# A change to a kernel

A Trainium2 kernel in Tile for eight cores. Each change is traced through the code before it is run; then its result is given, and at the end why.

## The inputs

From the reference program:

~~~python
D_MODEL = 1024
BATCH = 1
SEQ = 2048
DEPTH = 1
MIX_W = D_MODEL
POOL_W = MIX_W // 2
POOL_GROUPS = 4
POOL_GC = POOL_W // POOL_GROUPS
POOL_WINDOWS = (2, 4, 8, 16)
RWKV_C = MIX_W - POOL_W
HEAD_N = 64
N_HEAD = RWKV_C // HEAD_N
DECAY_LORA = 64
ICLR_LORA = 64
GATE_LORA = 128
SHIFT_COLS = 3 * RWKV_C + DECAY_LORA + ICLR_LORA + GATE_LORA
IN_COLS = POOL_W + SHIFT_COLS
D_FF = ((8 * D_MODEL // 3 + 255) // 256) * 256
RMS_EPS = 1e-6
GN_EPS = 64e-5
kernel_name = "hybrid_pool_rwkv7_adaln_block"
_drawn_inputs = setup_float32
def setup_float32(seed: int = 0) -> dict:
    key = jax.random.key(0)
    ks = iter(jax.random.split(key, 32))
    f32 = jnp.float32
    nrm = lambda shape, s: jax.random.normal(next(ks), shape, f32) * s
    uni = lambda shape, lo, hi: jax.random.uniform(next(ks), shape, f32, lo, hi)
    L, D, C = DEPTH, D_MODEL, RWKV_C
    return {
        "x": nrm((BATCH, SEQ, D), 1.0),
        "c": nrm((BATCH, D), 1.0),
        "ada_w": nrm((L, D, 6 * D), D ** -0.5),
        "ada_b": nrm((L, 6 * D), 0.02),
        "norm1_g": 1.0 + nrm((L, D), 0.02),
        "w_in": nrm((L, D, IN_COLS), D ** -0.5),
        "mu_shift": uni((L, SHIFT_COLS), 0.05, 0.95),
        "pool_w": nrm((L, POOL_GROUPS, POOL_GC, POOL_GC), POOL_GC ** -0.5),
        "pool_scale": 1.0 + nrm((L, POOL_W), 0.1),
        "w0": uni((L, C), -6.0, -1.0),
        "w_decay_up": nrm((L, DECAY_LORA, C), 0.5 * DECAY_LORA ** -0.5),
        "a0": nrm((L, C), 0.1),
        "w_iclr_up": nrm((L, ICLR_LORA, C), 0.5 * ICLR_LORA ** -0.5),
        "w_gate_up": nrm((L, GATE_LORA, C), GATE_LORA ** -0.5),
        "k_k": 0.85 + nrm((L, C), 0.02),
        "k_a": 1.0 + nrm((L, C), 0.02),
        "r_k": nrm((L, C), 0.1),
        "lnx_w": 1.0 + nrm((L, C), 0.02),
        "lnx_b": nrm((L, C), 0.02),
        "w_out": nrm((L, MIX_W, D), MIX_W ** -0.5),
        "norm2_g": 1.0 + nrm((L, D), 0.02),
        "w_ffn_gu": nrm((L, D, 2 * D_FF), D ** -0.5),
        "w_ffn_down": nrm((L, D_FF, D), D_FF ** -0.5),
        "final_g": 1.0 + nrm((D,), 0.02),
    }
def setup_float32(seed=0):
    import zlib
    import numpy as np
    out = dict(_drawn_inputs(seed))
    spreads = {}
    factors = {'norm1_g': 4.846,
     'w_decay_up': 10.176,
     'a0': 5.698,
     'k_a': 3.525,
     'lnx_w': 200.0,
     'lnx_b': 200.0,
     'norm2_g': 20.513,
     'final_g': 24.374,
     'pool_scale': 6.029,
     'k_k': 64.0}
    for name, (base, spread) in spreads.items():
        noise = np.random.default_rng([zlib.crc32(name.encode()), seed]).standard_normal(out[name].shape)
        drawn = base * np.exp(spread * noise) if base else spread * noise
        out[name] = __import__('jax').numpy.asarray(drawn.astype(out[name].dtype))
    for name, factor in factors.items():
        out[name] = (out[name] * factor).astype(out[name].dtype)
    return out
def setup_inputs():
    return {k: jnp.asarray(v).astype(jnp.bfloat16) for k, v in setup_float32(0).items()}
~~~

## The kernel

This version passes the check below.

~~~python
import ml_dtypes
import numpy as np
import concourse.bass as bass
import concourse.tile as tile
from concourse import mybir
from concourse.libnrt import PhysicalAddress, get_dma_mask_from_physical, logical_to_physical_core_id
BF = mybir.dt.bfloat16
F32 = mybir.dt.float32
AF = mybir.ActivationFunctionType
ALU = mybir.AluOpType
NCORE = 8
GROUPS = [list(range(NCORE))]
D = 1024
KD = 8
T = 2048
NT = T // NCORE
HALO = 16
NX = NT + HALO
POOL_W = 512
RC = 512
NP = 4
NCH = NT // 64
NU = NP * NCH
FF = 2816
NF = FF // 128
FA = 2
FB = 16
WINDOWS = (2, 4, 8, 16)
LAM = float(np.exp(-0.5))
RMS_EPS = 1e-6
GN_EPS = 64e-5
def input_shard_spec():
    return {}
def _bf(a):
    return np.ascontiguousarray(np.asarray(a, np.float32).astype(ml_dtypes.bfloat16))
def _constants():
    ident = np.eye(128)
    blk = np.kron(np.eye(2), np.ones((64, 64)))
    ones = np.ones((128, 128))
    ci = np.concatenate([np.eye(64) - 1.0 / 64] * 2, axis=0)
    r = np.arange(64)
    strict = (r[:, None] < r[None, :]).astype(np.float32)
    incl = (r[:, None] <= r[None, :]).astype(np.float32)
    low = (r[:, None] > r[None, :]).astype(np.float32)
    m = np.concatenate([-0.5 * strict, -0.5 * incl, strict, incl, -0.5 * low], axis=1)
    mask = np.concatenate([m, m], axis=0)
    reset = np.ones((128, NT))
    reset[:, ::64] = 0.0
    eye2 = np.concatenate([np.eye(64)] * 2, axis=0)
    sel = np.kron(np.eye(2), np.ones((64, 1)))
    return _bf(np.concatenate([ident, ones, ci, mask, reset, eye2, sel, blk], axis=1))
def _percore():
    tab = np.zeros((NCORE, 80), np.float32)
    for c in range(NCORE):
        tab[c, 0] = 1.0 if c > 0 else 0.0
        for q in range(7):
            tab[c, 1 + q] = 1.0 if q < c else 0.0
            tab[c, 65 + q] = 0.0 if q < c else 1.0
    return tab
def _poolfix():
    tab = np.zeros((NCORE, 64), np.float32)
    for c in range(NCORE):
        for g, w in enumerate(WINDOWS):
            for t in range(16):
                tab[c, g * 16 + t] = 1.0 / min(c * NT + t + 1, w)
    return tab
def kernel(tc, ins, outs):
    nc = tc.nc
    out = outs[0]
    pid = nc.partition_id()
    V, S, P, G, Q = nc.vector, nc.scalar, nc.tensor, nc.gpsimd, nc.sync
    cst_np = _constants()
    NCST = cst_np.shape[1]
    cst_d = nc.inline_tensor(cst_np, name="cst")
    core_d = nc.inline_tensor(_percore(), name="pcore")
    pfix_d = nc.inline_tensor(_poolfix(), name="pfix")
    x = ins["x"][0]
    ada_w = ins["ada_w"][0]
    w_in = ins["w_in"][0]
    from contextlib import ExitStack
    ctx = ExitStack()
    with ctx:
        cp = ctx.enter_context(tc.sbuf_pool(name="cp", bufs=1))
        ps = ctx.enter_context(tc.psum_pool(name="ps", bufs=1))
        gup = ExitStack()
        wgp = gup.enter_context(tc.sbuf_pool(name="wgp", bufs=1, side="right"))
        def psum(tag, shape, dt=F32):
            return ps.tile(shape, dt, name=tag, tag=tag, bufs={"a": 3, "b": 5}[tag])
        def ct(shape, dt, name):
            return cp.tile(shape, dt, name=name)
        cst = ct([128, NCST], BF, "cst")
        off = [0]
        def cut(n):
            off[0] += n
            return cst[:, off[0] - n:off[0]]
        ident, ones, ci, mask, reset, eye2, sel, blk = cut(128), cut(128), cut(64), cut(320), cut(NT), cut(64), cut(2), cut(128)
        pcore = ct([128, 80], F32, "pcore")
        pfix = ct([128, 64], F32, "pfix")
        par = ct([128, 112], F32, "par")
        xT = ct([128, KD, NT], BF, "xT")
        mixT = ct([128, KD, NT], BF, "mixT")
        gm1 = ct([128, 8], F32, "gm1")
        m2 = ct([128, 4, 8], F32, "m2")
        g2b = ct([128, D], BF, "g2b")
        gm2 = ct([128, 8], F32, "gm2")
        mh = ct([128, 1], F32, "mh")
        w_out = wgp.tile([128, KD, D], BF, name="w_out")
        guA = wgp.tile([128, KD, 2, FA * 128], BF, name="guA")
        zctx = ExitStack()
        zp = zctx.enter_context(tc.sbuf_pool(name="zp", bufs=1))
        def zt(shape, dt, name, bufs=1):
            return zp.tile(shape, dt, name=name, tag=name, bufs=bufs)
        zwctx = ExitStack()
        zwp = zwctx.enter_context(tc.sbuf_pool(name="zw", bufs=1, side="right"))
        def zw(shape, dt, name, bufs=1):
            return zwp.tile(shape, dt, name=name, tag=name, bufs=bufs)
        win = zw([128, KD, POOL_W + 3 * RC + 256], BF, "win")
        sxctx = ExitStack()
        sxp = sxctx.enter_context(tc.sbuf_pool(name="sx", bufs=1, side="right"))
        def sx(shape, dt, name, bufs=1):
            return sxp.tile(shape, dt, name=name, tag=name, bufs=bufs)
        LC = POOL_W + 3 * RC
        xr = sx([128, 2, D], BF, "xr")
        xh = sx([HALO, D], BF, "xh")
        ada = sx([128, 6, D], BF, "ada")
        stc = sx([1, 128], BF, "stc")
        stg = sx([128, 128], BF, "stg")
        adar = ada_w.rearrange("k (j n) -> k j n", j=6)[bass.ds(pid * 128, 128), :, :]
        winr = w_in.rearrange("(k p) n -> p k n", p=128)
        hb = ((pid + 7) % 8) * NT + (NT - HALO)
        S.dma_start(out=cst[:, 0:128], in_=cst_d[:, 0:128])
        Q.dma_start(out=stc[:], in_=ins["c"][:, bass.ds(pid * 128, 128)])
        Q.dma_start(out=ada[:, 0:2, :], in_=adar[:, 0:2, :])
        Q.dma_start(out=xh[:], in_=x[bass.ds(hb, HALO), :])
        for b in range(2):
            Q.dma_start(out=xr[:, b], in_=x[bass.ds(pid * NT + b * 128, 128), :])
        warm = zt([128, 512], BF, "warm")
        V.memset(warm[:], 0.0)
        table = zt([1, 1], F32, "table")
        G.memset(table[:], 0.0)
        S.activation(table[:], table[:], AF.Tanh)
        def warm_up(n, pwm=None):
            pwm = psum("b", [128, 512]) if pwm is None else pwm
            for _ in range(n):
                P.matmul(pwm[:], lhsT=warm[:, 0:128], rhs=warm[:], start=True, stop=True)
        warm_up(9)
        cact = zt([128, 1], BF, "cact")
        cth = zt([128, 1], F32, "cth")
        ptc = psum("b", [128, 8], BF)[:, 0:1]
        P.transpose(ptc, stc[:], ident[0:1, 0:1])
        c_tanh = S.activation(cth[:], ptc, AF.Tanh, scale=0.5)
        V.scalar_tensor_tensor(cact[:], cth[:], 1.0, ptc, ALU.add, ALU.mult)
        row = 0
        prow = {}
        for i, (nm, n) in enumerate((("norm1_g", 8), ("mu_shift", 14), ("w0", 4), ("a0", 4), ("k_k", 4), ("k_a", 4), ("r_k", 4),
                                     ("norm2_g", 8), ("pool_scale", 4), ("lnx_w", 4), ("lnx_b", 4), ("ada_b", 48))):
            prow[nm] = row
            src = ins[nm].rearrange("a (n p) -> (a n) p", p=128)
            (G if i % 2 and n < 48 else Q).dma_start(out=stg[row:row + n, :], in_=src)
            row += n
        npar = row
        G.dma_start(out=pcore[:], in_=core_d[bass.ds(pid, 1), :].broadcast_to([128, 80]))
        wdec = zt([128, 2, RC], BF, "wdec")
        wgt = zt([128, RC], BF, "wgt")
        pw = zt([128, 4, 128], BF, "pw")
        V.memset(wdec[64:128, 0, :], 0.0)
        V.memset(wdec[0:64, 1, :], 0.0)
        Q.dma_start(out=win[:, :, LC:LC + 256], in_=winr[:, :, LC:LC + 256])
        Q.dma_start(out=cst[:, 128:], in_=cst_d[:, 128:])
        Q.dma_start(out=wdec[0:64, 0, :], in_=ins["w_decay_up"][0])
        Q.dma_start(out=wdec[64:128, 1, :], in_=ins["w_iclr_up"][0])
        for c0 in (2 * RC, RC, 3 * RC):
            Q.dma_start(out=win[:, :, c0:c0 + RC], in_=winr[:, :, c0:c0 + RC])
        Q.dma_start(out=ada[:, 2:, :], in_=adar[:, 2:, :])
        Q.dma_start(out=win[:, :, 0:POOL_W], in_=winr[:, :, 0:POOL_W])
        Q.dma_start(out=wgt[:], in_=ins["w_gate_up"][0])
        Q.dma_start(out=pfix[:], in_=pfix_d[bass.ds(pid, 1), :].broadcast_to([128, 64]))
        Q.dma_start(out=pw[:], in_=ins["pool_w"][0].rearrange("g c d -> c g d"))
        gur = ins["w_ffn_gu"][0].rearrange("(k p) (o n) -> p k o n", p=128, o=2)
        def load_gu(dst, f0, f1):
            b = 0 if f0 < FA else FA if f0 < FB else FB
            for o in range(2):
                Q.dma_start(out=dst[:, :, o, (f0 - b) * 128:(f1 - b) * 128], in_=gur[:, :, o, f0 * 128:f1 * 128])
        Q.dma_start(out=w_out[:], in_=ins["w_out"][0].rearrange("(k p) n -> p k n", p=128))
        load_gu(guA, 0, FA)
        def evac(dst, src):
            nc.any.tensor_copy(dst, src)
        V.memset(mh[:], -0.5)
        def mod_local(j0, n, snd):
            pm = psum("b", [128, 32])
            for j in range(n):
                for i in range(8):
                    P.matmul(pm[:, j * 8 + i:j * 8 + i + 1], lhsT=ada[:, j0 + j, i * 128:i * 128 + 128], rhs=cact[:], start=True, stop=True)
            V.tensor_scalar(snd, pm[:, 0:n * 8], 0.5, None, ALU.mult)
        m1s = sx([128, 16], F32, "m1s")
        m1 = sx([128, NCORE, 16], F32, "m1")
        mod_local(0, 2, m1s[:])
        sq = sx([128, D], BF, "sq", 2)
        sqb = sx([128, D], BF, "sq", 2)
        sst = sx([128, 4], F32, "sst")
        V.memset(sst[:, 2:3], 1.0)
        V.memset(sst[:, 3:4], 1.0)
        V.tensor_tensor_reduce(sqb[0:HALO], xh[:], xh[:], 1.0, 0.0, ALU.mult, ALU.add, sst[0:HALO, 2:3])
        S.activation(sq[:], xr[:, 0], AF.Square, accum_out=sst[:, 0:1])
        V.tensor_tensor_reduce(sqb[:], xr[:, 1], xr[:, 1], 1.0, 0.0, ALU.mult, ALU.add, sst[:, 1:2])
        msq = V.tensor_scalar(sst[:, 0:3], sst[:, 0:3], 1.0 / D, RMS_EPS, ALU.mult, ALU.add)
        with tc.collective(replica_groups=GROUPS, shared_outs=[m1[:]], sems=1) as cc:
            inc = cc.remote_dma_broadcast_einops(m1[:], m1s[:], remote_sem=cc.sems[0], repeat="R p f -> S p R f")
            cc.wait_inc(cc.sems[0], inc, acquire=[m1[:]])
        G.tensor_tensor(sst[:, 0:3], sst[:, 0:3], mh[:].broadcast_to([128, 3]), ALU.pow)
        def prm(nm, i):
            return par[:, prow[nm] + i:prow[nm] + i + 1]
        def prms(nm, n=4):
            return par[:, prow[nm]:prow[nm] + n]
        for kk in range(0, KD, 2):
            pt = psum("b", [128, 2, NT], BF)
            for k in (kk, kk + 1):
                for b in range(2):
                    P.transpose(pt[:, k - kk, b * 128:b * 128 + 128], xr[:, b, k * 128:k * 128 + 128], ident)
            S.copy(xT[:, kk:kk + 2, :], pt[:])
        ptp = psum("b", [128, 128], BF)
        P.transpose(ptp[:, 0:npar], stg[0:npar, :], ident[0:npar, 0:npar])
        V.tensor_copy(par[:, 0:npar], ptp[:, 0:npar])
        warm_up(3, psum("a", [128, 512]))
        dgr = sx([128, 3, 128], BF, "dgr")
        for i in (2, 0, 1):
            dg_last = V.tensor_scalar(dgr[:, i], ident, sst[:, i:i + 1], None, ALU.mult)
        ms1 = sx([128, 16], F32, "ms1")
        V.tensor_reduce(ms1[:], m1[:].rearrange("p r f -> p f r"), mybir.AxisListType.X, ALU.add)
        V.tensor_tensor(ms1[:], ms1[:], prms("ada_b", 16), ALU.add)
        V.scalar_tensor_tensor(gm1, ms1[:, 8:16], 1.0, prms("norm1_g", 8), ALU.add, ALU.mult)
        sh1 = ms1
        hT = zt([128, KD, NX], BF, "hT")
        for k in range(KD):
            px = psum("ababab"[k] if k < 6 else "b", [128, 512])
            if k > 5:
                warm_up(1, px)
            P.matmul(px[:, 0:HALO], lhsT=xh[:, k * 128:k * 128 + 128], rhs=dgr[0:HALO, 2, 0:HALO], start=True, stop=True)
            for b in range(2):
                P.matmul(px[:, HALO + b * 128:HALO + b * 128 + 128], lhsT=xr[:, b, k * 128:k * 128 + 128], rhs=dgr[:, b], start=True, stop=True)
            if k % 2:
                S.activation(hT[:, k, :], px[:, 0:NX], AF.Identity, scale=gm1[:, k:k + 1], bias=sh1[:, k:k + 1])
            else:
                V.tensor_scalar(hT[:, k, :], px[:, 0:NX], gm1[:, k:k + 1], sh1[:, k:k + 1], ALU.mult, ALU.add)
            if k % 4 == 3:
                V.tensor_scalar(hT[:, k - 3:k + 1, 0:HALO], hT[:, k - 3:k + 1, 0:HALO], pcore[:, 0:1], None, ALU.mult)
        omm = ct([128, 14], F32, "omm")
        V.tensor_scalar(omm[:], prms("mu_shift", 14), -1.0, 1.0, ALU.mult, ALU.add)
        hw = ct([128, 2, 4], F32, "hw")
        V.tensor_scalar(hw[:, 0], prms("w0"), 0.5, None, ALU.mult)
        V.tensor_scalar(hw[:, 1], prms("a0"), 0.5, None, ALU.mult)
        hka = ct([128, 4], F32, "hka")
        oka = ct([128, 4], F32, "oka")
        V.tensor_scalar(hka[:], prms("k_a"), 0.5, None, ALU.mult)
        V.tensor_scalar(oka[:], prms("k_a"), -0.5, 1.0, ALU.mult, ALU.add)
        warm_up(2, psum("a", [128, 512]))
        def zcols(c0):
            pz = psum("a", [128, 512])
            for k in range(KD):
                P.matmul(pz[:, 0:NT + 1], lhsT=win[:, k, c0:c0 + 128], rhs=hT[:, k, HALO - 1:NX], start=(k == 0), stop=(k == KD - 1))
            return pz
        def shifted(c0, dst):
            i = (c0 - POOL_W) // 128
            pz = zcols(c0)
            t = zt([128, NT], F32, "zs", 2)
            S.activation(t[:], pz[:, 0:NT], AF.Copy, scale=prm("mu_shift", i))
            V.scalar_tensor_tensor(dst, pz[:, 1:NT + 1], omm[:, i:i + 1], t[:], ALU.mult, ALU.add)
        l1 = zt([128, NT], BF, "l1")
        l2 = zt([128, NT], BF, "l2")
        shifted(LC, l1[:])
        S.activation(l1[0:64, :], l1[0:64, :], AF.Tanh)
        H2 = (slice(0, 64), slice(64, 128))
        snd = [zt([128, 2 * 128 + 64 * (g == 0)], BF, f"snd{g}") for g in range(2)]
        QY = zt([128, NP, NCH, 128], BF, "QY")
        GW, GB = ([None] * NP for _ in range(2))
        late, gating, tanhs, ends, pool_end, pe_end = [], [], [], [], [], []
        def ch(ap):
            return ap.rearrange("p (c t) -> p c t", t=64)
        def bc(ap, n=64):
            return ap.unsqueeze(2).broadcast_to([128, ap.shape[1], n])
        kTs, aTs, css, rnbs = [], [], [], []
        for q in range(NP):
            kT = zt([128, NT], BF, f"kT{q}")
            shifted(POOL_W + RC + q * 128, kT[:])
            ksq = zt([128, NT], BF, "ksq", 2)
            S.activation(ksq[:], kT[:], AF.Square, scale=prm("k_k", q))
            pu = psum("b", [128, 512])
            P.matmul(pu[:, 0:NT], lhsT=wdec[:, 0, q * 128:q * 128 + 128], rhs=l1[:], start=True, stop=True)
            P.matmul(pu[:, NT:2 * NT], lhsT=wdec[:, 1, q * 128:q * 128 + 128], rhs=l1[:], start=True, stop=True)
            sg = zt([128, NT], F32, "sg", 2)
            aT = zt([128, NT], BF, f"aT{q}")
            S.activation(sg[:], pu[:, 0:NT], AF.Tanh, bias=hw[:, 0, q:q + 1], scale=0.5)
            S.activation(aT[:], pu[:, NT:2 * NT], AF.Tanh, bias=hw[:, 1, q:q + 1], scale=0.5)
            V.tensor_scalar(sg[:], sg[:], 1.0, None, ALU.add)
            pk = psum("b", [128, 2, 2])
            for b in range(2):
                P.matmul(pk[:, b, :], lhsT=ksq[:, b * 128:b * 128 + 128], rhs=sel, start=True, stop=True)
            rn = zt([128, 2, 2], F32, "rn", 2)
            rnb = zt([128, 2, 2], BF, f"rnb{q}")
            V.tensor_scalar(rn[:], pk[:], 1e-24, None, ALU.max)
            G.tensor_tensor(rnb[:], rn[:], mh[:].unsqueeze(2).broadcast_to([128, 2, 2]), ALU.pow)
            rnbs.append(rnb)
            cs = zt([128, NT], F32, f"cs{q}")
            V.tensor_tensor_scan(cs[:], reset, sg[:], 0.0, ALU.mult, ALU.add)
            kTs.append(kT)
            aTs.append(aT)
            css.append(cs)
        m2s = ct([128, 32], F32, "m2s")
        mod_local(2, 4, m2s[:])
        V.tensor_copy(snd[0][:, 256:288], m2s[:])
        V.tensor_tensor(snd[0][:, 288:320], m2s[:], snd[0][:, 256:288], ALU.subtract)
        sxctx.close()
        exctx = ExitStack()
        exp_ = exctx.enter_context(tc.sbuf_pool(name="ex", bufs=1, side="right"))
        def ex(shape, dt, name, bufs=1):
            return exp_.tile(shape, dt, name=name, tag=name, bufs=bufs)
        def spread(pr, t):
            for b in range(2):
                for i, h in enumerate(H2):
                    P.matmul(pr[h, b * 128:b * 128 + 128], lhsT=t[:, b, i:i + 1].broadcast_to([128, 64]), rhs=ident, start=True, stop=True)
        def pair(q):
            rT = zt([128, NT], BF, "rT", 4)
            vT = zt([128, NT], BF, "vT", 4)
            kT, aT, cs = kTs[q], aTs[q], css[q]
            shifted(POOL_W + q * 128, rT[:])
            csv = ch(cs[:])
            Ep = zt([128, NCH, 66], BF, "Ep", 2)
            Em = zt([128, NT], BF, "Em", 2)
            lamc = zt([128, NCH], F32, "lamc", 2)
            lamn = zt([128, NCH], F32, "lamn", 2)
            G.memset(Ep[:, :, 0:2], 1.0)
            S.activation(Ep[:, :, 2:66], csv, AF.Exp, scale=-0.5 * LAM)
            S.activation(Em[:], cs[:], AF.Exp, scale=0.5 * LAM)
            S.activation(lamc[:], csv[:, :, 63], AF.Exp, scale=-0.5 * LAM)
            kp = zt([128, NT], BF, "kp", 4)
            V.tensor_scalar(kp[:], aT[:], hka[:, q:q + 1], oka[:, q:q + 1], ALU.mult, ALU.add)
            V.tensor_tensor(kp[:], kp[:], kT[:], ALU.mult)
            yield
            shifted(POOL_W + 2 * RC + q * 128, vT[:])
            kkn = zt([128, NT], BF, "kkn", 2)
            pr = psum("b", [128, 512])
            spread(pr, rnbs[q])
            V.scalar_tensor_tensor(kkn[:], kT[:], prm("k_k", q), pr[:, 0:NT], ALU.mult, ALU.mult)
            AR = zt([128, NCH, 128], BF, "AR", 4)
            Bt = zt([128, NT], BF, "Bt", 4)
            Kt = zt([128, NT], BF, "Kt", 4)
            Bh = zt([128, NT], BF, "Bh", 4)
            Kh = zt([128, NT], BF, "Kh", 4)
            V.tensor_tensor(AR[:, :, 0:64], ch(kkn[:]), Ep[:, :, 1:65], ALU.mult)
            V.scalar_tensor_tensor(Bt[:], aT[:], 1.0, kkn[:], ALU.add, ALU.mult)
            V.tensor_tensor(Bt[:], Bt[:], Em[:], ALU.mult)
            V.tensor_tensor(Kt[:], kp[:], Em[:], ALU.mult)
            V.tensor_tensor(AR[:, :, 64:128], ch(rT[:]), Ep[:, :, 2:66], ALU.mult)
            G.tensor_scalar(lamn[:], lamc[:], -0.5, None, ALU.mult)
            G.tensor_tensor(ch(Bh[:]), ch(Bt[:]), bc(lamn[:]), ALU.mult)
            G.tensor_tensor(ch(Kh[:]), ch(Kt[:]), bc(lamc[:]), ALU.mult)
            dg = zt([128, NCH, 64], BF, "dg", 4)
            G.tensor_tensor(dg[:], eye2.unsqueeze(1).broadcast_to([128, NCH, 64]), bc(lamc[:]), ALU.mult)
            yield
            W = ex([128, NCH, 320], BF, "W", 4)
            tk = ex([128, NCH, 320], BF, "tk", 4)
            N = zt([128, NCH, 192], BF, "N", 8)
            for c in range(NCH):
                cl = slice(c * 64, c * 64 + 64)
                pw_ = psum("b", [128, 512])
                for lo, hi, A, B in ((0, 128, Bt[:, cl], AR[:, c, :]), (128, 256, Kt[:, cl], AR[:, c, :]), (256, 320, AR[:, c, 0:64], Bt[:, cl])):
                    for h in H2:
                        P.matmul(pw_[h, lo:hi], lhsT=A[h], rhs=B[h], start=True, stop=True)
                V.tensor_tensor(W[:, c, :], pw_[:, 0:320], mask, ALU.mult)
            pool_end[:] = [G.tensor_tensor(N[:, :, 64:128], W[:, :, 0:64], eye2.unsqueeze(1).broadcast_to([128, NCH, 64]), ALU.add)]
            rkk = zt([128, NT], BF, "rkk", 4)
            G.tensor_tensor(rkk[:], rT[:], kp[:], ALU.mult)
            blk_r = zt([128, 128], BF, "blk_r", 4)
            G.tensor_scalar(blk_r[:], blk, prm("r_k", q), None, ALU.mult)
            yield
            pn = [psum("b", [128, 512]) for _ in range(2)]
            for c in range(NCH):
                o = (c % 2) * 192
                for lo, A, B in ((0, 256, 0), (128, 0, 256)):
                    for h in H2:
                        P.matmul(pn[c // 2][h, o + lo:o + lo + 64], lhsT=W[h, c, A:A + 64], rhs=W[h, c, B:B + 64], start=True, stop=True)
            for g in range(2):
                pv = pn[g][:, 0:384].rearrange("p (c b i) -> p c b i", c=2, b=3)
                nv = N[:, 2 * g:2 * g + 2, :].rearrange("p c (b i) -> p c b i", b=3)
                evac(nv[:, :, 0:3:2, :], pv[:, :, 0:3:2, :])
            yield
            for g in range(2):
                pt = psum("b", [128, 512])
                for c in (2 * g, 2 * g + 1):
                    cl = slice(c * 64, c * 64 + 64)
                    o = (c % 2) * 256
                    for i, (A, B) in enumerate(((vT[:, cl], ci), (Bh[:, cl], eye2), (Kh[:, cl], eye2), (AR[:, c, 0:64], eye2))):
                        for h in H2:
                            P.matmul(pt[h, o + i * 64:o + i * 64 + 64], lhsT=A[h], rhs=B[h], start=True, stop=True)
                evac(tk[:, 2 * g:2 * g + 2, 0:256], pt[:].rearrange("p (c f) -> p c f", c=2))
            if q == 0:
                shifted(LC + 128, l2[:])
                tanhs.append(S.activation(l2[:], l2[:], AF.Tanh, scale=0.5))
                V.tensor_scalar(l2[:], l2[:], 0.5, 0.5, ALU.mult, ALU.add)
            for it in range(5):
                last = it == 4
                N2 = zt([128, NCH, 192], BF, "N", 8)
                for g in range(2):
                    pn = psum("b", [128, 512])
                    for c in (2 * g, 2 * g + 1):
                        o = (c % 2) * 192
                        lo = 64 if last else 0
                        for h in H2:
                            P.matmul(pn[h, o + lo:o + 128], lhsT=N[h, c, 128:192], rhs=N[h, c, lo:128], start=True, stop=True)
                        if not last:
                            for h in H2:
                                P.matmul(pn[h, o + 128:o + 192], lhsT=N[h, c, 0:64], rhs=N[h, c, 128:192], start=True, stop=True)
                    pv = pn[:, 0:384].rearrange("p (c b i) -> p c b i", c=2, b=3)
                    if not last:
                        S.copy(N2[:, 2 * g:2 * g + 2, :].rearrange("p c (b i) -> p c b i", b=3)[:, :, 0:3:2, :], pv[:, :, 0:3:2, :])
                    V.tensor_tensor(N2[:, 2 * g:2 * g + 2, 64:128], pv[:, :, 1, :], N[:, 2 * g:2 * g + 2, 64:128], ALU.add)
                N = N2
                if it == 1:
                    pm = psum("b", [128, 512])
                    for c in range(NCH):
                        for h in H2:
                            P.matmul(pm[h, c * 64:c * 64 + 64], lhsT=W[h, c, 128:192], rhs=tk[h, c, 0:64], start=True, stop=True)
                    evac(tk[:, :, 256:320], pm[:, 0:256].rearrange("p (c f) -> p c f", c=NCH))
                yield
            pu = psum("b", [128, NCH, 128])
            for c in range(NCH):
                for h in H2:
                    P.matmul(pu[h, c, :], lhsT=N[h, c, 64:128], rhs=tk[h, c, 192:320], start=True, stop=True)
            Ub = zt([128, NCH, 128], BF, "Ub", 4)
            evac(Ub[:], pu[:])
            yield
            X = zt([128, 7, 128], BF, f"XG{q}")
            p3 = psum("b", [128, NCH, 128])
            for c in range(NCH):
                s = (c + 3) % 4
                for h in H2:
                    if c == 0:
                        P.matmul(p3[h, s, 0:64], lhsT=tk[h, c, 64:128], rhs=Ub[h, c, 0:64], start=True, stop=True)
                    else:
                        P.matmul(p3[h, s, 0:64], lhsT=Ub[h, c, 0:64], rhs=tk[h, c, 64:128], start=True, stop=True)
                for h in H2:
                    P.matmul(p3[h, s, 64:128], lhsT=tk[h, c, 64:128], rhs=Ub[h, c, 64:128], start=True, stop=False)
                for h in H2:
                    P.matmul(p3[h, s, 64:128], lhsT=tk[h, c, 128:192], rhs=tk[h, c, 0:64], start=False, stop=True)
            p2 = psum("b", [128, 64])
            for h in H2:
                P.matmul(p2[h], lhsT=tk[h, 2, 64:128], rhs=Ub[h, 2, 0:64], start=True, stop=True)
            X2 = zt([128, 64], BF, "X2", 4)
            V.tensor_tensor(X[:, 0:3, 0:64], p3[:, 0:3, 0:64], dg[:, 1:4, :], ALU.add)
            V.tensor_tensor(X[:, 3, 0:64], p3[:, 3, 0:64], dg[:, 0, :], ALU.add)
            V.tensor_tensor(X2[:], p2[:], dg[:, 2, :], ALU.add)
            S.copy(X[:, 0:4, 64:128], p3[:, :, 64:128])
            yield
            px = psum("b", [128, 2, 128])
            for h in H2:
                P.matmul(px[h, 0, :], lhsT=X[h, 0, 0:64], rhs=X[h, 3, :], start=True, stop=True)
            for h in H2:
                P.matmul(px[h, 1, 0:64], lhsT=X2[h], rhs=X[h, 2, 0:64], start=True, stop=True)
            for h in H2:
                P.matmul(px[h, 1, 64:128], lhsT=X[h, 2, 0:64], rhs=X[h, 1, 64:128], start=True, stop=True)
            S.copy(X[:, 4:7:2, 0:64], px[:, :, 0:64])
            V.tensor_tensor(X[:, 4:7:2, 64:128], px[:, :, 64:128], X[:, 0:3:2, 64:128], ALU.add)
            yield
            px = psum("b", [128, 2, 128])
            for h in H2:
                P.matmul(px[h, 0, 0:64], lhsT=X[h, 4, 0:64], rhs=X[h, 6, 0:64], start=True, stop=True)
            for h in H2:
                P.matmul(px[h, 0, 64:128], lhsT=X[h, 6, 0:64], rhs=X[h, 4, 64:128], start=True, stop=True)
            for h in H2:
                pe_end[:] = [P.matmul(px[h, 1, :], lhsT=X[h, 1, 0:64], rhs=X[h, 4, :], start=True, stop=True)]
            o = (q % 2) * 128
            ends[:] = [V.tensor_tensor(snd[q // 2][:, o + 64:o + 128], px[:, 0, 64:128], X[:, 6, 64:128], ALU.add),
                       S.copy(snd[q // 2][:, o:o + 64], px[:, 0, 0:64])]
            S.copy(X[:, 5, 0:64], px[:, 1, 0:64])
            V.tensor_tensor(X[:, 5, 64:128], px[:, 1, 64:128], X[:, 1, 64:128], ALU.add)
            def outputs():
                p4 = psum("b", [128, NCH, 128])
                for c in range(NCH):
                    for h in H2:
                        P.matmul(p4[h, c, 0:64], lhsT=eye2[h], rhs=AR[h, c, 64:128], start=True, stop=False)
                    for h in H2:
                        P.matmul(p4[h, c, 0:64], lhsT=Ub[h, c, 0:64], rhs=W[h, c, 64:128], start=False, stop=True)
                Qs = zt([128, NCH - 1, 64], BF, "Qs", 4)
                evac(Qs[:], p4[:, 1:, 0:64])
                yield
                for c in range(NCH):
                    for h in H2:
                        P.matmul(p4[h, c, 64:128], lhsT=Ub[h, c, 64:128], rhs=W[h, c, 64:128], start=True, stop=False)
                    for h in H2:
                        P.matmul(p4[h, c, 64:128], lhsT=tk[h, c, 0:64], rhs=W[h, c, 192:256], start=False, stop=(c == 0))
                    if c:
                        for h in H2:
                            P.matmul(p4[h, c, 64:128], lhsT=X[h, 2 + c, 64:128], rhs=Qs[h, c - 1, :], start=False, stop=True)
                        for h in H2:
                            P.matmul(p4[h, c, 0:64], lhsT=X[h, 2 + c, 0:64], rhs=Qs[h, c - 1, :], start=True, stop=True)
                    if c < NCH - 1:
                        yield
                evac(QY[:, q], p4[:])
                yield
            late.append(outputs())
            def gates():
                pb = psum("b", [128, 512])
                P.matmul(pb[:, 0:NT], lhsT=wgt[:, q * 128:q * 128 + 128], rhs=l2[:], start=True, stop=True)
                P.matmul(pb[:, NT:2 * NT], lhsT=blk_r[:], rhs=rkk[:], start=True, stop=True)
                gw = zt([128, NT], BF, f"gw{q}")
                gb = zt([128, NT], BF, f"gb{q}")
                GW[q] = gw
                GB[q] = gb
                if q > 1:
                    S.activation(gw[:], pb[:, 0:NT], AF.Copy, scale=prm("lnx_w", q))
                    with tc.issue_after(ends[0].ins):
                        V.tensor_tensor(gb[:], pb[:, NT:2 * NT], vT[:], ALU.mult)
                        V.scalar_tensor_tensor(gb[:], gb[:], prm("lnx_b", q), pb[:, 0:NT], ALU.add, ALU.mult)
                    yield
                gt = zt([128, 2 * NT], BF, "gt", 2)
                S.copy(gt[:], pb[:])
                G.tensor_tensor(gb[:], gt[:, NT:2 * NT], vT[:], ALU.mult)
                G.tensor_scalar(gb[:], gb[:], prm("lnx_b", q), None, ALU.add)
                G.tensor_tensor(gb[:], gb[:], gt[:, 0:NT], ALU.mult)
                G.tensor_scalar(gw[:], gt[:, 0:NT], prm("lnx_w", q), None, ALU.mult)
                yield
            gating.append(gates())
        mb = zt([128, 6, NX], F32, "mb")
        def mixer_z(g):
            pz = psum("a", [128, 512])
            for k in range(KD):
                P.matmul(pz[:, 0:NX], lhsT=win[:, k, g * 128:g * 128 + 128], rhs=hT[:, k, :], start=(k == 0), stop=(k == KD - 1))
            S.copy(mb[:, g], pz[:, 0:NX])
        def mixer_y(g):
            w = WINDOWS[g]
            E = G
            u = s = mb[:, g]
            n, m = 1, 0
            while n < w:
                s2 = mb[:, 4 + m % 2]
                m += 1
                E.tensor_tensor(s2[:, 2 * n - 1:NX], s[:, 2 * n - 1:NX], s[:, n - 1:NX - n], ALU.add)
                s = s2
                n *= 2
            dT = zt([128, NT], BF, "dT", 4)
            hd = zt([128, HALO], F32, "phd", 4)
            E.tensor_tensor(hd[:], s[:, HALO:2 * HALO], pfix[:, g * 16:g * 16 + 16], ALU.mult)
            E.tensor_tensor(dT[:, 0:HALO], hd[:], u[:, HALO:2 * HALO], ALU.subtract)
            if E is V:
                V.scalar_tensor_tensor(dT[:, HALO:], s[:, 2 * HALO:], 1.0 / w, u[:, 2 * HALO:], ALU.mult, ALU.subtract)
            else:
                G.tensor_scalar(s[:, 2 * HALO:], s[:, 2 * HALO:], 1.0 / w, None, ALU.mult)
                G.tensor_tensor(dT[:, HALO:], s[:, 2 * HALO:], u[:, 2 * HALO:], ALU.subtract)
            return dT
        def mixer_o(g, dT):
            py = psum("a", [128, 512])
            P.matmul(py[:, 0:NT], lhsT=pw[:, g, :], rhs=dT[:], start=True, stop=True)
            S.activation(mixT[:, g, :], py[:, 0:NT], AF.Copy, scale=prm("pool_scale", g))
        dTs = {}
        def wide():
            for g in (3, 2, 1, 0):
                mixer_z(g)
                with tc.issue_after(pool_end[0].ins):
                    dTs[g] = mixer_y(g)
                yield
            for g in (3, 2):
                mixer_o(g, dTs[g])
                yield
        def half_out(p, d, i, k, **flags):
            return P.matmul(p[:, i, :], lhsT=w_out[:, k, (d + i) * 128:(d + i) * 128 + 128], rhs=mixT[:, k, :], **flags)
        pos = []
        def pooled():
            pos.extend([psum("a", [128, 2, NT]) for _ in range(3)])
            for k in (3, 2, 1, 0):
                for j in range(3):
                    for i in range(2):
                        half_out(pos[j], 2 * j, i, k, start=(k == 3 and i == 0), stop=False)
                    yield
        def output_of(q):
            g = late[q]
            next(g)
            yield
            for _ in g:
                pass
            if q < 2:
                next(gating[q])
        first = (0, 2, 4, 6)
        todo = [(first[q], q, pair(q)) for q in range(NP)] + [(14, None, wide())]
        rnd = 0
        while todo:
            for item in list(todo):
                at, q, gen = item
                if at <= rnd and next(gen, item) is item:
                    todo.remove(item)
                    if q is not None and q < NP - 1:
                        todo.append((rnd, None, output_of(q)))
            rnd += 1
        gat = [ex([128, NCORE, 2 * 128 + 64 * (g == 0)], BF, f"gat{g}") for g in range(2)]
        with tc.collective(replica_groups=GROUPS, shared_outs=[gat[0][:], gat[1][:]], sems=2) as cc:
            inc = [cc.remote_dma_broadcast_einops(gat[g][:], snd[g][:], remote_sem=cc.sems[g], repeat="R p f -> S p R f") for g in range(2)]
            for g in range(2):
                cc.wait_inc(cc.sems[g], inc[g], acquire=[gat[g][:]])
        gv4 = [gat[g][:, :, 0:256].rearrange("p r (q f) -> p r q f", q=2) for g in range(2)]
        geps = ct([128, 1], F32, "geps")
        V.memset(geps[:], GN_EPS)
        root = ex([128, 1], F32, "root")
        with tc.issue_after(tanhs[-1].ins):
            S.activation(root[:], geps[:], AF.Sqrt)
        pool_half = pooled()
        for _ in range(2):
            next(pool_half)
        with tc.issue_after(pe_end[0].ins):
            for g in (1, 0):
                mixer_o(g, dTs[g])
        next(gating[2])
        next(late[3])
        next(gating[3])
        pY = [psum("b", [128, 2, NT]) for _ in range(2)]
        def carried(g):
            P.matmul(pY[g][:], lhsT=ident, rhs=QY[:, 2 * g:2 * g + 2, :, 64:128], start=True, stop=False)
        carried(0)
        fill = [pool_half] * 2 + [late[3]] * 4 + [pool_half] * 6
        St = [ex([128, 2, 64], BF, f"St{g}") for g in range(2)]
        for r in range(1, NCORE - 1):
            for g in range(2):
                pp = psum("b", [128, 2, 64])
                for q in range(2):
                    for h in H2:
                        hop = P.matmul(pp[h, q, :], lhsT=gv4[g][h, r, q, 0:64], rhs=gv4[g][h, r - 1, q, 64:128], start=True, stop=True)
                last_s = V.tensor_tensor(gv4[g][:, r, :, 64:128], pp[:], gv4[g][:, r, :, 64:128], ALU.add)
                with tc.issue_after(hop.ins):
                    next(fill.pop(0))
        for g in range(2):
            prev = gv4[g][:, bass.ds((pid + 7) % 8, 1), :, 64:128]
            V.tensor_scalar(St[g][:].unsqueeze(1), prev, pcore[:, 0:1], None, ALU.mult)
        m2f = m2[:].rearrange("p j n -> p (j n)")
        with tc.issue_after(last_s.ins):
            V.tensor_reduce(m2f, gat[0][:, :, 256:320].rearrange("p r (l f) -> p f r l", l=2), mybir.AxisListType.XY, ALU.add)
        V.tensor_tensor(m2f, m2f, par[:, prow["ada_b"] + 16:prow["ada_b"] + 48], ALU.add)
        V.scalar_tensor_tensor(gm2, m2[:, 2, :], 1.0, prms("norm2_g", 8), ALU.add, ALU.mult)
        ysq = ex([128, NP, NT], BF, "ysq")
        ygw = []
        vr = ex([128, NP, 2, 2], BF, "vr")
        carried(1)
        for g in range(2):
            py = pY[g]
            for q in (2 * g, 2 * g + 1):
                for h in H2:
                    last_y = P.matmul(py[h, q % 2, :], lhsT=St[g][h, q % 2, :], rhs=QY[h, q, :, 0:64], start=False, stop=(q % 2 == 1))
            S.activation(ysq[:, 2 * g:2 * g + 2, :], py[:], AF.Square)
            pv = psum("b", [128, 2, 2, 2])
            for q in range(2):
                for b in range(2):
                    P.matmul(pv[:, q, b, :], lhsT=ysq[:, 2 * g + q, b * 128:b * 128 + 128], rhs=sel, start=True, stop=True)
            sd = ex([128, 8], F32, f"sd{g}")
            S.activation(sd[:], pv[:].rearrange("p q b h -> p (q b h)"), AF.Sqrt, scale=1.0 / 64, bias=geps[:])
            with nc.allow_low_precision("bf16 row scale"):
                V.reciprocal(vr[:, 2 * g:2 * g + 2].rearrange("p q b h -> p (q b h)"), sd[:])
            for q in (2 * g, 2 * g + 1):
                yg = ex([128, NT], BF, f"yg{q}")
                V.tensor_tensor(yg[:], py[:, q % 2, :], GW[q][:], ALU.mult)
                ygw.append(yg)
        for q in range(NP):
            pr = psum("b", [128, 512])
            spread(pr, vr[:, q])
            t = ex([128, NT], BF, "ytmp", 2)
            V.tensor_tensor(t[:], pr[:, 0:NT], ygw[q][:], ALU.mult)
            V.tensor_tensor(mixT[:, 4 + q, :], t[:], GB[q][:], ALU.add)
        pos.append(psum("b", [128, 2, NT]))
        with tc.issue_after(last_y.ins):
            for _ in pool_half:
                pass
            for k in range(4):
                for i in range(2):
                    half_out(pos[3], 6, i, k, start=(k == 0 and i == 0), stop=False)
        dgb = cp.tile([128, KD, 128], BF, name="dgb")
        for dc in range(KD):
            G.tensor_scalar(dgb[:, dc], ident, m2[:, 3, dc:dc + 1], None, ALU.mult)
        exctx.close()
        zwctx.close()
        zctx.close()
        wop = gup.enter_context(tc.sbuf_pool(name="wo", bufs=1, side="right"))
        guB = wop.tile([128, KD, 2, (FB - FA) * 128], BF, name="guB")
        load_gu(guB, FA, 10)
        load_gu(guB, 10, FB)
        bctx = ExitStack()
        bp = bctx.enter_context(tc.sbuf_pool(name="bp", bufs=1))
        def bt(shape, dt, name, bufs=1):
            return bp.tile(shape, dt, name=name, tag=name, bufs=bufs)
        guC = bt([128, KD, 2, (NF - FB) * 128], BF, "guC")
        load_gu(guC, FB, NF)
        def gu(k, o, f):
            t, f0 = (guA, 0) if f < FA else (guB, FA) if f < FB else (guC, FB)
            return t[:, k, o, (f - f0) * 128:(f - f0) * 128 + 128]
        w_dn = bt([128, NF, D], BF, "w_dn")
        dnr = ins["w_ffn_down"][0].rearrange("(k p) n -> p k n", p=128)
        for f0, f1 in ((0, 6), (6, 12), (12, 17), (17, 22)):
            Q.dma_start(out=w_dn[:, f0:f1, :], in_=dnr[:, f0:f1, :])
        fgb = bt([128, 512], BF, "fgb")
        comb = bt([128, 128], F32, "comb")
        V.tensor_copy(comb[:, 0:64], eye2)
        V.tensor_copy(comb[:, 64:128], eye2)
        for i, h in enumerate(H2):
            Q.dma_start(out=fgb[h], in_=ins["final_g"].rearrange("(a n) -> a n", a=2)[i:i + 1].broadcast_to([64, 512]))
        x1T = bt([128, KD, NT], BF, "x1T")
        h2T = bt([128, KD, NT + 1], BF, "h2T")
        sq2 = bt([128, KD, NT], BF, "sq2")
        V.tensor_copy(h2T[:, :, NT], m2[:, 1, :])
        for k in (4, 5):
            for d in (0, 2):
                for i in range(2):
                    half_out(pos[d // 2], d, i, k, start=False, stop=False)
        for d in range(0, KD, 2):
            for i in range(2):
                for k in range(6 if d < 4 else 4, KD):
                    half_out(pos[d // 2], d, i, k, start=False, stop=(k == KD - 1 and i == 1))
            for dc in (d, d + 1):
                po = pos[d // 2][:, dc % 2, :]
                V.scalar_tensor_tensor(x1T[:, dc, :], po, m2[:, 0, dc:dc + 1], xT[:, dc, :], ALU.mult, ALU.add)
                if dc % 2:
                    V.tensor_scalar(h2T[:, dc, 0:NT], x1T[:, dc, :], gm2[:, dc:dc + 1], None, ALU.mult)
                elif dc % 4 == 0:
                    G.tensor_scalar(h2T[:, dc, 0:NT], x1T[:, dc, :], gm2[:, dc:dc + 1], None, ALU.mult)
                else:
                    S.activation(h2T[:, dc, 0:NT], x1T[:, dc, :], AF.Copy, scale=gm2[:, dc:dc + 1])
                S.activation(sq2[:, dc, :], x1T[:, dc, :], AF.Square)
        act = bt([128, NF, NT], BF, "act")
        prods = []
        def ffn_mm(f):
            pgt, pup = psum("b", [128, 512]), psum("a", [128, 512])
            for o, p in enumerate((pgt, pup)):
                for k in range(KD):
                    P.matmul(p[:, 0:NT + 1], lhsT=gu(k, o, f), rhs=h2T[:, k, :], start=(k == 0), stop=(k == KD - 1))
            prods.append((pgt, pup))
        ffn_mm(0)
        pss = psum("b", [128, 2])
        for b in range(2):
            for k in range(KD):
                P.matmul(pss[:, b:b + 1], lhsT=sq2[:, k, b * 128:b * 128 + 128], rhs=ones[:, 0:1], start=(k == 0), stop=(k == KD - 1))
        ms2 = bt([128, 2], F32, "ms2")
        rsb = bt([128, 2, 2], BF, "rsb")
        rs2 = bt([128, NT], F32, "rs2")
        V.tensor_scalar(ms2[:], pss[:], 1.0 / D, RMS_EPS, ALU.mult, ALU.add)
        G.tensor_tensor(ms2[:], ms2[:], mh[:].broadcast_to([128, 2]), ALU.pow)
        V.tensor_copy(rsb[:, 0], ms2[:])
        V.tensor_tensor(rsb[:, 1], ms2[:], rsb[:, 0], ALU.subtract)
        ffn_mm(1)
        pr = psum("b", [128, 512])
        for b in range(2):
            for i in range(2):
                P.matmul(pr[:, b * 128:b * 128 + 128], lhsT=rsb[:, i, b:b + 1].broadcast_to([128, 128]), rhs=ident, start=(i == 0), stop=(i == 1))
        V.tensor_copy(rs2[:], pr[:, 0:NT])
        ffn_mm(2)
        for f in range(NF):
            if f >= 3:
                ffn_mm(f)
            pgt, pup = prods.pop(0)
            sg = bt([128, NT], BF, "sg", 2)
            tg = bt([128, NT], F32, "tg", 2)
            tu = bt([128, NT], F32, "tu", 2)
            bs = bt([128, 2], F32, "bs", 2)
            V.tensor_copy(bs[:, 0:1], pgt[:, NT:NT + 1])
            V.tensor_copy(bs[:, 1:2], pup[:, NT:NT + 1])
            V.tensor_tensor(tg[:], pgt[:, 0:NT], rs2[:], ALU.mult)
            S.activation(sg[:], tg[:], AF.Silu, bias=bs[:, 0:1])
            V.tensor_tensor(tu[:], pup[:, 0:NT], rs2[:], ALU.mult)
            V.scalar_tensor_tensor(act[:, f, :], tu[:], bs[:, 1:2], sg[:], ALU.add, ALU.mult)
            if f == 2:
                for hf in range(2):
                    pg = psum("b", [128, 512])
                    for d in range(4):
                        dc = hf * 4 + d
                        P.matmul(pg[:, d * 128:d * 128 + 128], lhsT=ones, rhs=dgb[:, dc], start=True, stop=True)
                    S.copy(g2b[:, hf * 512:hf * 512 + 512], pg[:])
            for i in range(max(0, f - 2), f + 1 if f == NF - 1 else f - 1):
                V.tensor_tensor(w_dn[:, i, :], w_dn[:, i, :], g2b[:], ALU.mult)
        gup.close()
        ob = bt([128, 4, 512], BF, "ob")
        with tc.sbuf_pool(name="fin", bufs=1, side="right") as fp:
            ov = out[0].rearrange("(r b p) (h d) -> b h p r d", b=4, p=64, h=2)
            for b in range(4):
                tok = slice(b * 64, b * 64 + 64)
                fin = fp.tile([128, NCORE - 1, 512], BF, name=f"fin{b}")
                py = psum("b", [128, 512])
                for f in range(NF):
                    for n, h in enumerate(H2):
                        P.matmul(py[h], lhsT=act[:, f, tok], rhs=w_dn[:, f, n * 512:n * 512 + 512], start=(f == 0), stop=False)
                for d in range(4):
                    for n, h in enumerate(H2):
                        P.matmul(py[h, d * 128:d * 128 + 128], lhsT=x1T[:, n * 4 + d, tok], rhs=ident, start=False, stop=(d == 3))
                junk = bt([128, 512], BF, "junk", 2)
                ssf = bt([128, 3], F32, "ssf", 2)
                tmp = bt([128, 512], F32, "tmp", 2)
                S.activation(junk[:], py[:], AF.Square, accum_out=ssf[:, 0:1])
                V.tensor_tensor(tmp[:], py[:], fgb[:], ALU.mult)
                pc = psum("a", [128, 2])
                P.matmul(pc[:, 0:1], lhsT=comb[:], rhs=ssf[:, 0:1], start=True, stop=True)
                V.tensor_scalar(ssf[:, 1:2], pc[:, 0:1], 1.0 / D, RMS_EPS, ALU.mult, ALU.add)
                G.tensor_tensor(ssf[:, 2:3], ssf[:, 1:2], mh[:, 0:1], ALU.pow)
                V.tensor_scalar(ob[:, b, 0:256], tmp[:, 0:256], ssf[:, 2:3], None, ALU.mult)
                S.activation(ob[:, b, 256:512], tmp[:, 256:512], AF.Copy, scale=ssf[:, 2:3])
                with tc.collective(replica_groups=GROUPS, shared_outs=[fin[:]], sems=2, stream=f"out{b}") as cc:
                    for arm in tc.SwitchCoreId([mybir.EngineType.Pool, mybir.EngineType.SP], n=128):
                        rank = arm.logical % NCORE
                        first = arm.logical - rank
                        def phys(r):
                            return logical_to_physical_core_id(first + r, arm.node_id_4)
                        def mask(r):
                            return get_dma_mask_from_physical(phys(r), phys(0))
                        def near(r):
                            return int(mask(r).bit_count() == 16)
                        if rank:
                            to = PhysicalAddress.from_phys(phys(0), node_id=arm.node_id_4)
                            cc.remote_dma(fin[:, rank - 1, :], ob[:, b, :], remote_sem=cc.sems[near(rank)], pid=to.pnc, routing_id=to.rid, dma_engine_mask=mask(rank))
                        else:
                            cc.wait_entry_barrier(synchronizes=[fin[:]])
                            for n, h in enumerate(H2):
                                Q.dma_start(out=ov[b, n, :, 0], in_=ob[h, b, :])
                            for side in (1, 0):
                                rs = [r for r in range(1, NCORE) if near(r) == side]
                                cc.wait_inc(cc.sems[side], sum(mask(r).bit_count() for r in rs), acquire=[fin[:, r - 1, :] for r in rs])
                                while rs:
                                    n = next(i for i in range(1, len(rs) + 1) if i == len(rs) or rs[i] != rs[0] + i)
                                    r, rs = rs[0], rs[n:]
                                    for i, h in enumerate(H2):
                                        Q.dma_start(out=ov[b, i, :, r:r + n], in_=fin[h, r - 1:r - 1 + n, :])
        bctx.close()
~~~

## The check

Each version is built for the chip and then run in the instruction-level simulator with its race detector on. The run must end, and the outputs must be finite and agree with the reference within bounds. A version can fail by a data race, a semaphore race, a deadlock, NaN or inf, wrong values, a read of memory that it has not written, or a refusal by the build. The simulator fills memory that was never written with NaN and refuses most reads of bytes that still belong to an earlier tile. Tile gives a tile its slot at its first write; tiles of one tag take their slots in the order in which the code first writes them, while other ready work may be reordered; a deadlock over slots is found when the kernel is built. The race detector takes semaphore waits and drains, with what follows from them, as order. Queue order serves between TensorE's matmuls and transposes, except in the row-tile case below; on another engine it does not order a compute instruction's write after an earlier compute instruction's read, whatever the distance. It also counts as data races, when nothing orders them, two engines on one PSUM bank and 32-partition quadrant, reads included; two matmuls from different row tiles of one tiling mode into one bank and quadrant; and two Pool instructions in which different Q7 cores both read or both write the same 16 partitions, the cores being counted from each operand's start partition. A wait on an engine's compute instruction covers its earlier compute instructions. Most reads of SBUF or PSUM bytes last written under another tensor's name are refused, padding included.

## Change 1, to the kernel above

~~~diff
--- before.py
+++ after.py
@@ -520,7 +520,7 @@
                 G.tensor_scalar(gw[:], gt[:, 0:NT], prm("lnx_w", q), None, ALU.mult)
                 yield
             gating.append(gates())
-        mb = zt([128, 6, NX], F32, "mb")
+        mb = zt([128, 8, NX], F32, "mb")
         def mixer_z(g):
             pz = psum("a", [128, 512])
             for k in range(KD):
@@ -528,11 +528,11 @@
             S.copy(mb[:, g], pz[:, 0:NX])
         def mixer_y(g):
             w = WINDOWS[g]
-            E = G
+            E = G if g > 1 else V
             u = s = mb[:, g]
             n, m = 1, 0
             while n < w:
-                s2 = mb[:, 4 + m % 2]
+                s2 = mb[:, 4 + 2 * (g > 1) + m % 2]
                 m += 1
                 E.tensor_tensor(s2[:, 2 * n - 1:NX], s[:, 2 * n - 1:NX], s[:, n - 1:NX - n], ALU.add)
                 s = s2
@@ -548,15 +548,16 @@
                 G.tensor_tensor(dT[:, HALO:], s[:, 2 * HALO:], u[:, 2 * HALO:], ALU.subtract)
             return dT
         def mixer_o(g, dT):
-            py = psum("a", [128, 512])
+            py = psum("b", [128, 512])
             P.matmul(py[:, 0:NT], lhsT=pw[:, g, :], rhs=dT[:], start=True, stop=True)
             S.activation(mixT[:, g, :], py[:, 0:NT], AF.Copy, scale=prm("pool_scale", g))
         dTs = {}
         def wide():
             for g in (3, 2, 1, 0):
                 mixer_z(g)
-                with tc.issue_after(pool_end[0].ins):
-                    dTs[g] = mixer_y(g)
+                if g > 1:
+                    with tc.issue_after(pool_end[0].ins):
+                        dTs[g] = mixer_y(g)
                 yield
             for g in (3, 2):
                 mixer_o(g, dTs[g])
@@ -602,19 +603,22 @@
         with tc.issue_after(tanhs[-1].ins):
             S.activation(root[:], geps[:], AF.Sqrt)
         pool_half = pooled()
-        for _ in range(2):
-            next(pool_half)
-        with tc.issue_after(pe_end[0].ins):
+        with tc.issue_after(ends[0].ins):
             for g in (1, 0):
-                mixer_o(g, dTs[g])
+                dTs[g] = mixer_y(g)
         next(gating[2])
         next(late[3])
         next(gating[3])
+        with tc.issue_after(pe_end[0].ins):
+            for _ in range(6):
+                next(pool_half)
+        for g in (1, 0):
+            mixer_o(g, dTs[g])
         pY = [psum("b", [128, 2, NT]) for _ in range(2)]
         def carried(g):
             P.matmul(pY[g][:], lhsT=ident, rhs=QY[:, 2 * g:2 * g + 2, :, 64:128], start=True, stop=False)
         carried(0)
-        fill = [pool_half] * 2 + [late[3]] * 4 + [pool_half] * 6
+        fill = [late[3]] * 4 + [pool_half] * 6
         St = [ex([128, 2, 64], BF, f"St{g}") for g in range(2)]
         for r in range(1, NCORE - 1):
             for g in range(2):
@@ -624,7 +628,8 @@
                         hop = P.matmul(pp[h, q, :], lhsT=gv4[g][h, r, q, 0:64], rhs=gv4[g][h, r - 1, q, 64:128], start=True, stop=True)
                 last_s = V.tensor_tensor(gv4[g][:, r, :, 64:128], pp[:], gv4[g][:, r, :, 64:128], ALU.add)
                 with tc.issue_after(hop.ins):
-                    next(fill.pop(0))
+                    if fill:
+                        next(fill.pop(0))
         for g in range(2):
             prev = gv4[g][:, bass.ds((pid + 7) % 8, 1), :, 64:128]
             V.tensor_scalar(St[g][:].unsqueeze(1), prev, pcore[:, 0:1], None, ALU.mult)
~~~

### Trace

1. The diff in order:
 - `mb` grows from 6 to 8 rows of NX = 272 fp32 (pool zp).
 - `mixer_y` takes engine V for g ≤ 1 and G for g > 1. Scratch rows become 4/5 for g ≤ 1 and 6/7 for g > 1.
 - `mixer_o` takes its PSUM tile from tag "b" (5 slots) instead of "a" (3).
 - `wide` calls `mixer_y` for 3 and 2 only.
 - After the gather, `mixer_y(1)` and `mixer_y(0)` run under `issue_after(ends[0].ins)`. Six `pool_half` steps come under `pe_end`, then `mixer_o(1)` and `mixer_o(0)`.
 - `fill` shrinks from 12 to 10 entries, and the pop is guarded.

2. SBUF space. One row is 272 × 4 = 1088 B, so growth is 2176 B per partition. The fullest stage is cp + wgp + zw + zp + ex, with each tile padded to 32 B.
 - cp: cst 1090 × 2 = 2180, padded to 2208; pcore 320; pfix 256; par 448; xT and mixT 8192; g2b 2048; dgb 2048; m2 and m2s 256; omm 64; gm1, gm2, mh, hw, hka, oka and geps 7 × 32 = 224. Total 16064.
 - wgp: 16384 + 8192 = 24576. zw: 8 × 2304 × 2 = 36864.
 - zp, once-only tiles: warm 1024, table/cact/cth 96, wdec 2048, wgt 1024, pw 1024, hT 4352, l1 and l2 1024, snd 640 + 512, QY 4096. Subtotal 15840.
 - zp, first loop: zs 2048, kT 2048, ksq 1024, sg 2048, aT 2048, rn 64, rnb 128, cs 4096. Subtotal 13504, running 29344.
 - zp, pairs: rT and vT 4096, Ep 1088, Em 1024, lamc and lamn 128, kp 2048, kkn 1024, AR 4096, Bt/Kt/Bh/Kh 8192, dg 2048, N 12288, rkk 2048, blk_r 1024, Ub 4096, XG 7168, X2 512, Qs 1536, gw and gb 4096, gt 2048. Subtotal 58560, running 87904.
 - zp, mixer: mb 8704, dT 2048, phd 256. Total zp 98912.
 - ex: W and tk 20480, gat 5120 + 4096, root 32, St 512, ysq 2048, vr 32, sd 64, yg 2048, ytmp 1024. Total 35456.
 - Sum: 16064 + 24576 + 36864 + 98912 + 35456 = 211872. The Trainium skill's SBUF page gives 224 KiB active less 16 KiB of descriptor scratch, about 208 KiB. The sum leaves about 1,000 B. The sx stage is smaller than ex (about 24.5 KB), and the later bp stage has no `mb`. The space holds, narrowly; small constants the builder may place are not printed.

3. `mixer_y` indices. For g = 3, w = 16: m = 0..3 writes rows 6, 7, 6, 7, and the last s is row 7. For g = 2: 6, 7, 6. For g = 1: 4, then 5. For g = 0: 4. Are unwritten columns read? Step n writes from column 2n−1, and the next step, with n doubled, reads from its own n−1, the same column. After the last step reads begin at HALO = 16, and the widest case wrote from 15. Every scratch read has a writer under the name `mb`.

4. Rows 4/5 on V and 6/7 on G share no bytes, and inputs `mb[:, g]` are separate rows written by `S.copy` in `mixer_z`. Within V, `mixer_y(0)` overwrites row 4, which `mixer_y(1)` read at n = 2 (`s[:, 3:272]`, `s[:, 1:270]`). That write after read on one engine is an access history on one tile; both accesses are ordinary instructions outside any critical section, so the ordering wait is Tile's to emit.

5. Is the V arm legal and equal? `E is V` now holds for g ≤ 1: `V.scalar_tensor_tensor(dT[:, HALO:], s[:, 2 * HALO:], 1.0 / w, u[:, 2 * HALO:], ALU.mult, ALU.subtract)` gives s/w − u, over 240 columns on both sides. The G arm scales first and subtracts, the same value. Operands are SBUF, start partition 0, fp32 in and bf16 out; both inputs share a quadrant, so the VectorE hold and hang conditions in the Trainium skill are not met. No reduction is involved.

6. Generators. Pair 3 takes next 13 times, rounds 6 to 18, setting `ends` and `pe_end` in round 18. `wide` begins at round 14: z/y(3), z/y(2), z(1), z(0), o(3), o(2) by round 19. So `dTs` holds 3 and 2 when `wide` uses them, and 1 and 0 are filled before the later `mixer_o` calls. `pool_end` was set long before 14. After the loop `ends[0]` is pair 3's V instruction, on the same engine as the deferred `mixer_y`, so the edge points backwards in program order.

7. `pool_half` has 12 yields: k = 3, 2, 1, 0 by three j. The first six cover k = 3 and 2, whose `mixT` rows come from `wide`. k = 1 and 0 come only from `fill`, written after `mixer_o(1)` and `mixer_o(0)`. No read precedes its writer. `start` still occurs only at k = 3, i = 0; the i = 1 half finds clear bits and overwrites, later k accumulate. Six plus six exhausts the generator's yields, and the later `for _ in pool_half` finds no matmul left.

8. `late[3]` yields after Qs, after c = 0, 1, 2, then after the final `evac`. One earlier next plus four in `fill` reaches that evacuation at the fourth hop. `carried(1)`, which reads QY for q = 3, follows all hops. There are 12 hop turns: ten pop, and the last two find `fill` empty and skip through the guard.

9. Tag "a": after six steps all three slots are held by `pos[0..2]` until the x1T stage. Would `mixer_o` then starve? Its tile is now in "b", so no. `mixer_z` tiles are freed by `S.copy` before.

10. Tag "b" after the loop, in first-write order: pb of gate 2, p4 of `late[3]`, pb of gate 3, py(1), py(0), pY[0], then pp. Only p4 and pY[0] are long-lived. pb tiles are freed by S and V instructions that wait on no later slot. py needs dT from V and an `S.activation` copy. With p4 and pY[0] held, three slots rotate for pp, each freed by its V add. pY[1] is first written at `carried(1)`, when p4 has gone.
 Inside the loop, py(3) and py(2) enter while p4 of q = 2 may be held across one round; four slots remain and their readers stand earlier in the code. No cycle appears.

11. PSUM contact: each py owns its bank. The matmul writes it and S then reads it by a true dependency, and a "b" successor waits for the release. Two live tiles never share a bank, so no collision arises.

12. Weighing: no certain fault was met. The riskiest items are the roughly 1,000 B left in SBUF, closed by step 2's sum, and the V reuse of row 4, closed by both accesses lying in one tracked tile. The forecast is that the version passes, with a build refusal for space as the main remaining doubt.

Verdict before the run: it passes the check (chance of passing: 85 in 100).

### Result

The version passed the check.

## Why change 1 passed

A near version deadlocked:

~~~text
concourse.bass_interp.DeadlockException: Deadlock detected!
Tile a_2178 (needed by I-2179, InstMatmult from kernel.py::552) is waiting for a slot of tag 'a' (without tag= or offset=, a tile's tag is its name) of pool 'ps' (bufs=3); all of that tag's slots are held by a_2163, a_2164, a_2165.
If the tiles on a line above must be live at the same time, raise bufs= for their tag or give some of them another tag.
Core 0, ins I-2180, InstActivation from kernel.py::553 deadlocked waiting for instruction I-2179, InstMatmult from kernel.py::552 to complete in instruction I-2180
[cut]
~~~

From that version to this one:

~~~diff
--- before.py
+++ after.py
@@ -549,5 +549,5 @@
             return dT
         def mixer_o(g, dT):
-            py = psum("a", [128, 512])
+            py = psum("b", [128, 512])
             P.matmul(py[:, 0:NT], lhsT=pw[:, g, :], rhs=dT[:], start=True, stop=True)
             S.activation(mixT[:, g, :], py[:, 0:NT], AF.Copy, scale=prm("pool_scale", g))
~~~

The fault that this line avoids lies in tag "a", which has three slots. In the changed order six steps of `pool_half` run before `mixer_o(1)` and `mixer_o(0)`. Those steps write all three tiles of `pos.extend([psum("a", [128, 2, NT]) for _ in range(3)])`, and these stay live until the `x1T` reads before the feed-forward matmuls.

If `mixer_o` asked for a fourth "a" tile, it would wait for a slot whose release depends on `pos` being finished. `pos` needs `mixT` rows 1 and 0, which only those `mixer_o` calls write. That is a cycle.

The line `py = psum("b", [128, 512])` prevents it. Tag "b" has five slots; from `mixer_o(1)` to the last hop only p4 of `late[3]` and `pY[0]` are long-lived there, so py and the hop tiles rotate.

The near version differs only in that line. Its message says a tile of tag 'a', needed by an InstMatmult, waits while all slots are held by a_2163, a_2164, a_2165; the InstActivation I-2180 then waits for that matmul. The three holders are consecutive and are `pos[0..2]`, by the code the only "a" tiles still live there; lines 552 and 553, counted from the hunk header `@@ -549,5 +549,5 @@`, are the matmul and the activation in `mixer_o`. The deciding rule, that a tile waits while all slots of its tag are held, comes from the message. The kernel before the change took only two `pool_half` steps before `mixer_o`, leaving one "a" slot free.

On a chip. No chip run of this version is shown, and a pass in the simulator leaves that open.

The trace in hindsight. Step 9 decided it: three "a" slots held by `pos`, and `mixer_o` moved to "b"; the near run bears out that cycle. Step 10 closes the "b" side.

Step 6 is right in "Pair 3 takes next 13 times, rounds 6 to 18". The generator yields 12 times (three before the first pn, one after its evac, five in the loop, then after Ub, X and the first px), so 13 calls is right, and rounds 6 to 18 are 13: that holds. Its "o(3), o(2) by round 19" also holds, from rounds 18 and 19.

Recounted: 2176 B of growth, 12 hop turns against 10 `fill` entries. The pass settles that the build accepts the space, which step 2 left subject to unprinted constants, and that tag "b" has no cycle.

To carry over. When work that opens long-lived accumulators is moved ahead of a helper whose output they still need, count the slots of the helper's PSUM tag at that point and check that one can be released without the helper.
